# A change to a kernel

A Trainium2 kernel in raw Bass. Each change is traced through the code before it is run; then its result is given, and at the end why.

## The inputs

From the reference program:

~~~python
D_MODEL = 1024
BATCH = 1
SEQ = 512
DEPTH = 1
CHUNK = 64
LEFT_CHUNKS = 8
BAND = (LEFT_CHUNKS + 1) * CHUNK
ATT_HEADS = 8
ATT_HEAD_DIM = 64
ATT_WIDTH = ATT_HEADS * ATT_HEAD_DIM
MAX_REL = 128
LRU_WIDTH = D_MODEL
LRU_BLOCKS = 16
LRU_BLOCK = LRU_WIDTH // LRU_BLOCKS
CONV_WIDTH = 4
LRU_C = 8.0
D_FF = 2816
N_SUB = 3
EPS = 1e-6
PROJ_SIZES = (ATT_WIDTH, ATT_WIDTH, ATT_WIDTH, LRU_WIDTH, LRU_WIDTH, D_MODEL, D_MODEL)
PROJ_WIDTH = sum(PROJ_SIZES)
DEPTH_2 = 2
GRID_W = 64
CTX_LEN = 256
HEAD_DIM = 64
ROPE_FREQS = HEAD_DIM // 4
ROPE_THETA = 10000.0
Q_BLOCK = 128
ATTN_SCALE = HEAD_DIM ** -0.5
FOURIER_GROUP_DIM = 64
FOURIER_GROUPS = (3 * D_MODEL // 8) // FOURIER_GROUP_DIM
FOURIER_WIDTH = FOURIER_GROUPS * FOURIER_GROUP_DIM
DIFF_HEADS = D_MODEL // 256
DIFF_QK_WIDTH = DIFF_HEADS * 2 * HEAD_DIM
DIFF_V_DIM = 2 * HEAD_DIM
DIFF_V_WIDTH = DIFF_HEADS * DIFF_V_DIM
GQA_Q_HEADS = D_MODEL // 128
GQA_GROUP = 4
GQA_KV_HEADS = GQA_Q_HEADS // GQA_GROUP
N_MOD = 6
def setup_inputs(seed=0):
    out = dict(first_inputs(seed))
    for name, value in second_inputs(seed + 1).items():
        if name != "x":
            out[name + "_2"] = value
    return out
def setup_inputs(seed=0):
    import zlib
    import numpy as np
    out = dict(_drawn_inputs(seed))
    spreads = {}
    factors = {'norm_post': 3.062,
     'conv_b': 3.051,
     'lru_ba': 8.0,
     'lru_bx': 8.0,
     'b_mod_2': 2.752,
     'g_pre_mix_2': 7.346,
     'g_post_mix_2': 7.45,
     'g_pre_mlp_2': 6.726,
     'g_post_mlp_2': 7.8,
     'q_norm_2': 8.0,
     'k_norm_2': 8.0,
     'diff_lambda_2': 3.195,
     'diff_subln_2': 8.0,
     'conv_dw_bias_2': 8.0,
     'conv_ln_g_2': 8.0,
     'conv_ln_b_2': 25.245}
    for name, (base, spread) in spreads.items():
        noise = np.random.default_rng([zlib.crc32(name.encode()), seed]).standard_normal(out[name].shape)
        drawn = base * np.exp(spread * noise) if base else spread * noise
        out[name] = __import__('jax').numpy.asarray(drawn.astype(out[name].dtype))
    for name, factor in factors.items():
        out[name] = (out[name] * factor).astype(out[name].dtype)
    return out
~~~

## The kernel

This version passes the check below. Parts that the changes do not touch are left out, as marked.

~~~python
from contextlib import ExitStack, contextmanager
import math
import numpy as np
import concourse.bass as bass
from concourse import mybir
F32 = mybir.dt.float32
F32R = mybir.dt.float32r
ACT = mybir.ActivationFunctionType
ALU = mybir.AluOpType
AX = mybir.AxisListType
P = 128
D = 1024
KD = D // P
L = 512
LC = 256
TT = L + LC
# ... lines 17 to 20 left out
PANEL = 2048
# ... lines 22 to 26 left out
def tiles_of(w, rows, cols):
    part = w[rows, :][:, cols] if not isinstance(cols, slice) else w[rows, cols]
# ... lines 29 to 50 left out
    up = [[up_gu(wgu, c, 0), up_gu(wgu, c, 1)] for c in range(n)]
# ... lines 52 to 56 left out
def mlp_panels(w1, w2):
    n = FF2 // CW
    out = cols_panels(w1, 0, CW)
    for c in range(1, n):
        out += cols_panels(w1, c * CW, (c + 1) * CW) + [tiles_of(w2, slice((c - 1) * CW, c * CW), slice(0, D))]
    return out + [tiles_of(w2, slice(FF2 - CW, FF2), slice(0, D))]
def dft_panels(n):
    a = 2 * np.pi * (np.outer(np.arange(n), np.arange(n)) % n) / n
    m = (np.concatenate([np.cos(a), -np.sin(a)], axis=1) / math.sqrt(64 * n)).astype(np.float32)
    return [full(tiles_of(m, slice(r, r + 2 * P), slice(0, 2 * n))) for r in range(0, n, 2 * P)]
# ... lines 67 to 83 left out
def rope_tables():
# ... lines 85 to 87 left out
    cos = np.concatenate([np.cos(a) for a in ang for _ in range(2)])
# ... lines 89 to 97 left out
class Counts:
# ... lines 99 to 106 left out
    def up(self, kind, key=None, by=1):
        s = self.sem(kind)
        self.count[kind] += by
        if key is not None:
            self.name(kind, key, kind, self.count[kind])
        return s, by
# ... lines 113 to 118 left out
    def at(self, kind, key, plus=0):
        if self.known is None:
            return self.sem(kind), 1
        sem_kind, v = self.known[(kind, key)]
        out = v + plus
        assert not isinstance(out, int) or out > 0, (kind, key, plus)
        return self.sem(sem_kind), out
    @contextmanager
    def loop(self, eng, n):
        before = dict(self.count)
# ... lines 129 to 136 left out
PAR = {n: sum(m for _, m in PAR_SIZES[:i]) for i, (n, _) in enumerate(PAR_SIZES)}
NPAR = sum(m for _, m in PAR_SIZES)
CST_SIZES = [("ident", 128), ("block", 128), ("dft64", 256)]
CST = {n: sum(m for _, m in CST_SIZES[:i]) for i, (n, _) in enumerate(CST_SIZES)}
NCST = sum(m for _, m in CST_SIZES)
N_FFN = 3 * (FF1 // CW)
N_MLP = 2 * (FF2 // CW)
class Mlp:
    def __init__(self, name, gated, T, first, mod0, mods):
        self.name, self.gated, self.T, self.p0, self.mod0 = name, gated, T, first, mod0
# ... lines 147 to 150 left out
        self.lead, self.half, self.trips = mods
# ... lines 152 to 154 left out
    def panel(self, c):
        return self.p0 + self.UP + (c - 1) * (self.UP + 1)
    def lead_mods(self, n):
        return self.mod0 + sum(self.lead[:n]), self.lead[n]
    def loop_mods(self, u):
        return self.mod0 + sum(self.lead) + u * self.half, self.half
class Rows:
    def __init__(self, tag, T):
        self.tag, self.rows, self.units = tag, [], []
        for t in range(4):
            for half in ((None,) if tag == "d" else (0, 1)):
                for g in range(1 if T <= L else 2):
                    self.units.append((t, half, g))
                    for i in (range(4) if g == 0 else range(4, 6)):
                        js = (0, 1) if half is None else (half,)
                        self.rows.append((len(self.units) - 1, i, js, 0 if g == 0 else L, TT))
        self.steps = [(r, j) for r, row in enumerate(self.rows) for j in row[2]]
# ... lines 172 to 174 left out
    def first_steps(self):
        return self.steps[:self.lead]
    def next_steps(self, r):
        n = len(self.steps) // len(self.rows)
        return self.steps[self.lead + n * r:self.lead + n * (r + 1)]
    def __getitem__(self, r):
        n, i, js, k0, k1 = self.rows[r]
        return self.units[n], i, js, k0, k1
    def unit(self, n):
        return self.units[n]
    def unit_no(self, r):
        return self.rows[r][0]
    def unit_start(self, r):
        return r == 0 or self.rows[r - 1][0] != self.rows[r][0]
    def unit_end(self, r):
        return r == len(self.rows) - 1 or self.rows[r + 1][0] != self.rows[r][0]
    def slot(self, j):
# ... lines 192 to 200 stand in the diff
        q = "dq" if self.tag == "d" else "gq"
        if g == 1 and self.tag == "d":
            return "ctx_kept", X(q, t)
        return "roped", X(q, t)
def program(nc, ctx, io, C, first, n_panels, stop):
    sem, up, at, known = C.sem, C.up, C.at, C.known
# ... lines 207 to 209 left out
    whi = sb("whi", [2, PANEL], F32R)
    wlo = sb("wlo", [2, PANEL], F32R)
# ... lines 212 to 274 left out
    with ExitStack() as s:
# ... lines 276 to 279 left out
        with ExitStack() as s2:
            qh = sb("qh", [2, L], F32R, s2)
            pr2 = sb("pr2", [2, 2, TT], F32, s2)
# ... lines 283 to 285 left out
            with ExitStack() as s3:
                kh2 = sb("kh2", [TT], F32R, s3)
                ql = sb("ql", [2, L], F32R, s3)
        with ExitStack() as s2:
            ch = sb("ch", [4, TT], F32R, s2)
            cl = sb("cl", [4, TT], F32R, s2)
            with ExitStack() as s3:
                aq = sb("aq", [4, TT], F32, s3)
# ... lines 294 to 323 left out
    def lin(a, b, i):
        return a if i is None else i * b + a
    raw_loaded = [sem("raw_loaded0"), sem("raw_loaded1")]
    mod_loaded = [sem("mod_loaded0"), sem("mod_loaded1")]
    hi_ready, lo_ready, panel_used = sem("hi_ready"), sem("lo_ready"), sem("panel_used")
    mod_read, mod_used = sem("mod_read"), sem("mod_used")
    first = {**{n: 10 ** 6 for n in ("mix1", "ffn2", "mix2", "mlp1", "mix3", "mlp2")}, **first}
    MLPS = {"ffn1": Mlp("ffn1", True, L, first["ffn1"], 8, ((2, 2), 3, 4)),
            "ffn2": Mlp("ffn2", True, L, first["ffn2"], 36, ((), 2, 5)),
            "mlp1": Mlp("mlp1", False, TT, first["mlp1"], 56, ((), 2, 7)),
            "mlp2": Mlp("mlp2", False, L, first["mlp2"], 84, ((), 0, 7))}
    LAYER, TOKENS = {"mix2": 0, "mix3": 1}, {"mix2": TT, "mix3": L}
# ... lines 336 to 340 left out
    LAST_UNIT = {(st, tag): len(ROWS(st, tag).units) - 1 for st in LAYER for tag in "dg"}
    SCORE_ORDER, TURN_ORDER = (2, 0, 1, 3), (1, 3, 0, 2)
    head_bank = lambda u, w: (3 * (u % 2) + (1, 2, 1, 0)[w - 1], 3 * P if w == 1 else 0)
    def split_keys(st, tag, t):
        if tag == "g":
# ... lines 346 to 355 stand in the diff
        "n0": (None, (L, 0, 8, ("norm_pre", 0))),
        "n1": ((L, 16, 0.5, ("norm_post", 0)), (L, 24, 32, ("norm_pre", 8))),
        "n2": ((L, 40, 1.0, ("norm_post", 8)), (L, 48, 56, ("norm_pre", 16))),
        "n3": ((L, 64, 0.5, ("norm_post", 16)), (TT, l0, l0 + 8, ("g_pre_mix", 0))),
# ... lines 360 to 365 left out
    OUT_BANK = lambda T, half, t: 4 * half + t if T <= L else (6 * half + t) % 8
# ... lines 367 to 386 left out
    def next_panel(norm):
        return first[NEXT[norm]]
# ... lines 389 to 395 left out
    def _(sp):
# ... lines 397 to 413 left out
    def _(pool):
        def in_quarters(s):
            for q in range(4):
                c = slice(q * PANEL // 4, (q + 1) * PANEL // 4)
                ins = pool.tensor_tensor(wlo[:, s, c], raw[:, s, c], whi[:, s, c].bitcast(F32), ALU.subtract)
# ... lines 419 to 435 left out
        for st in [s for s in ORDER if s in NORMS and NORMS[s][0]]:
# ... lines 437 to 440 left out
    def _(act):
        already_split = set()
        def split(p, i=None, by=0):
            if p >= n_panels or (i is None and p in already_split):
# ... lines 445 to 447 left out
            if p >= 2:
                act.wait_ge(panel_used, lin(p - 1, by, i))
            act.activation(whi[:, p % 2, :], raw[:, p % 2, :], ACT.Copy).then_inc(hi_ready, 1)
# ... lines 451 to 463 left out
        def gate_rows(st, banks):
            for g, _ in groups(NORMS[st][0][0]):
                b = banks[2 * g]
                act.wait_ge(*at("gate_sums", (st, g)))
                ins = act.activation(grow[:, g, :], ps[:, b:b + 2, :].rearrange("p a n -> p (a n)"), ACT.Copy)
                ins.then_inc(*up("gate_row", (st, g)))
            C.name("gate_rows", st, *C.labels[("gate_row", (st, g))])
        def norm(st, finish=None):
# ... lines 472 to 487 left out
        def norm_tail(st):
# ... lines 489 to 503 left out
            else:
                for t in TILES(L):
                    act.wait_ge(*at("x_turned", t))
                    act.activation(xout[:, t, :, :].rearrange("p k n -> p (k n)"), ps[:, LAST_BANKS[t]:LAST_BANKS[t] + 2, :].rearrange("p a n -> p (a n)"),
                                   ACT.Copy).then_inc(*up("out_kept", t))
        def mlp(m):
# ... lines 510 to 512 left out
            def units(c, p, i=None, mods=(0, 0)):
                for n in range(2):
# ... lines 515 to 518 left out
                    if m.gated or n == 1:
                        act.wait_ge(panel_used, lin(p + (n if m.gated else 0) + 1, m.per_trip, i))
# ... lines 521 to 529 left out
                    if c >= 2:
                        act.wait_ge(panel_used, lin(down_panel(m, c - 2) + 1, m.per_trip, i))
                    elif i is not None:
                        act.wait_ge(panel_used, lin(p, m.per_trip, i))
                    act.activation(dhi[:, c % 2, n, 0:T], tmp[:, n, 0:T], ACT.Copy).then_inc(*up("hid_hi"))
# ... lines 535 to 553 left out
        for t in TILES(L):
# ... lines 555 to 558 left out
            act.activation(x[:, t, :], ps[:, b:b + 2, :].rearrange("p a n -> p (a n)"), ACT.Copy).then_inc(*up("x_kept", t))
# ... lines 560 to 564 left out
        def keep_half(st, t, half):
            act.wait_ge(*at("y_half", (st, half, t)))
            act.activation(yt[:, t, half * 512:half * 512 + 512], ps[:, OUT_BANK(NORMS[st][0][0], half, t), :], ACT.Copy)\
               .then_inc(*up("y", (st, t) if half else (st, t, "first")))
# ... lines 569 to 576 left out
        def mix1():
            p0 = first["mix1"]
# ... lines 579 to 583 left out
            for r in range(4):
                p = p0 + 2 * r
                split(p + 1)
                for n in range(2):
# ... lines 588 to 592 left out
                    act.activation(xpad[:, n, 3:3 + L], ps[:, n, :], ACT.Copy).then_inc(*up("xcopy", (r, n)))
# ... lines 594 to 613 left out
            p = p0 + 8
            act.wait_ge(*at("rec", (3, 1)))
            for a in range(2):
                split(p + a + 1)
                for n in range(2):
                    act.wait_ge(*at("out", (p + a, n)))
                    act.activation(qf[:, 2 * a + n, :], ps[:, 2 * a + n, :], ACT.Copy).then_inc(*up("q", 2 * a + n))
            split(p + 3)
            split(p + 4)
            for a in range(2):
                split(p + 5 + a)
                for t in range(4):
                    act.wait_ge(*at("out", (p + 4 + a, t)))
                    c = (t % 2) * 512 + a * CW
                    act.activation(x[:, 4 + t // 2, c:c + CW], ps[:, t + 4 * a, 0:CW], ACT.Copy).then_inc(*up("v", (a, t)))
# ... lines 629 to 638 left out
            def keep_transposed(u):
                for j in TURN_ORDER:
# ... lines 641 to 644 left out
                    act.activation(pt[:, u % 2, j, j * P:L], ps[:, b, c:c + L - j * P], ACT.Copy).then_inc(*up("pt", (u, j)))
# ... lines 646 to 657 left out
            for k in range(KD):
                act.activation(bhi[:, k, :], y[:, k, 0:L], ACT.Copy).then_inc(*up("bhi", ("rec", k)))
            for j in range(2):
                p = p0 + 14 + 7 * j
                for b, q in (("a", p), ("r", p + 3)):
                    for a in range(2):
                        split(q + a + 1)
                        for n in range(2):
                            t = 2 * a + n
                            act.wait_ge(*at("out", (q + a, n)))
                            prev = ("a" if b == "r" else "r", j if b == "r" else j - 1)
                            if prev[1] >= 0:
                                act.wait_ge(*at("merged", (prev[1], prev[0], t)))
# ... lines 671 to 674 left out
            for t in range(4, 6):
                b = 4 + 2 * (t % 2)
                act.wait_ge(*at("ctx_in", t))
                act.activation(x[:, t, :], ps[:, b:b + 2, :].rearrange("p a n -> p (a n)"), ACT.Copy).then_inc(*up("ctx_turned", t))
                C.name("x_new", ("n3", t), *C.labels[("ctx_turned", t)])
            p = p0 + 28
            act.wait_ge(panel_used, p)
            for k in range(KD):
                act.wait_ge(*at("merged", (k // 4, "r", k % 4)))
                act.activation(bhi[:, k, :], y[:, k, 0:L], ACT.Copy).then_inc(*up("bhi", ("out", k)))
            last_halves("n2", L, p)
        def mix2(st):
            X = lambda *k: (st,) + k
            l, T, p0 = LAYER[st], TOKENS[st], first[st]
            norm_before = "n3" if l == 0 else "n5"
            panel = [p0]
# ... lines 691 to 693 left out
            def keep_hi(tag, nt, dst, src):
                for k in range(nt):
                    act.wait_ge(*at("ready", X(tag, k)))
                    act.activation(dst[:, k, 0:T], src(k), ACT.Copy).then_inc(*up("c_hi", X(tag, k)))
# ... lines 698 to 709 left out
            def keep_conv(n):
                act.wait_ge(*at("conv", X(n)))
                act.activation(vp[:, n, 0:T], cv[:, 0:T], ACT.Copy).then_inc(*up("conv_kept", X(n)))
            def row_exp(rows, r, j):
# ... lines 714 to 718 left out
                b = rows.bank(r, j)
                s = ps[:, b:b + 2, :].rearrange("p a n -> p (a n)")[:, k0:k1] if k0 == 0 else ps[:, b, 0:k1 - k0]
                act.activation(pr2[:, r % 2, rows.slot(j), 0:k1 - k0], s, ACT.Exp, bias=small[:, c:c + 1],
                               accum_out=small[:, c + 4:c + 5]).then_inc(*up("exp", X(rows.tag, r, j)))
# ... lines 723 to 744 stand in the diff
                o = slice(0, P) if half is None else slice(64 * half, 64 * half + 64)
                a, b = GROUPS[g]
                act.wait_ge(*at("pv", X(rows.tag, uno)))
                act.wait_ge(*at("q_lo", X(rows.tag, uno, 1 if half is None else half)))
                act.activation(aq[o, t, a:b], ps[o, 6 + uno % 2, 0:b - a], ACT.Copy).then_inc(*up("kept", X(rows.tag, uno)))
            def attention(rows):
                for step in rows.first_steps():
# ... lines 752 to 760 stand in the diff
                        keep_output(rows, r - 1)
                    u, i, js, k0, k1 = rows[r]
                    act.wait_ge(*at("tr", X(rows.tag, r)))
                    if rows.unit_start(r) and rows.unit_no(r) >= 1:
                        act.wait_ge(*at("pv", X(rows.tag, rows.unit_no(r) - 1)))
# ... lines 766 to 768 left out
                    act.activation(pt2[:, 0:n, q0:q0 + P], src, ACT.Copy).then_inc(*up("pt", X(rows.tag, r)))
                    for step in steps[1 if rows.tag == "d" else 0:]:
# ... lines 771 to 775 left out
            def head_squares(tag, src, T, source, free):
                act.wait_ge(*at(*source))
                act.wait_ge(*at(*free))
                act.activation(pr2[:, 0, 0, 0:T], src, ACT.Square).then_inc(*up("hsq", X(tag)))
# ... lines 780 to 784 left out
            act.dma_start(pr2[:, 0, 0, 0:256], io["lv"][:, l, :]).then_inc(*up("lv", st, 16))
            act.wait_ge(*at("lv_sums", st))
            act.activation(small[:, 66:68], small[:, 64:66], ACT.Exp).then_inc(*up("lv_exp", st))
            for a in range(2):
                next_split()
                for n in range(2):
                    act.wait_ge(*at("out", (panel[0] - 1, n)))
                    act.wait_ge(*at("roped", X("dk", 2 * a + n)))
                    act.activation(dk[:, 2 * a + n, L:TT], ps[:, 2 * (2 * a + n) % 4 + 1, 0:LC], ACT.Copy)\
# ... lines 794 to 797 left out
            for a in range(2):
                next_split()
                for n in range(2 if T > L else 0):
                    act.wait_ge(*at("roped", X("dq", 2 * a + n)))
# ... lines 802 to 808 stand in the diff
                    act.wait_ge(*at("out", (panel[0] - 1, t)))
                    act.activation(dv[:, t, a * CW:(a + 1) * CW], ps[:, DV_BANK[t], 0:CW], ACT.Copy).then_inc(*up("dv", X(a, t)))
            act.wait_ge(panel_used, panel[0])
            act.wait_ge(*at("ctx_kept", X("dk", 3)))
            key_hi("d", 3)
            attention(rows)
            for t in range(4):
                head_norm(("sub", t), aq[:, t, 0:T], T, ("kept", X("d", rows.last_unit_of(t))),
                          ("hsum", X(("sub", t - 1))) if t else ("tr", X("d", len(rows) - 1)))
            keep_hi("d", 4, ch, lambda k: aq[:, k, 0:T])
            gates("d", 0)
            gates("d", 1)
            act.wait_ge(*at("out", (p0 + 11, 3)))
            act.dma_start(rope[:, :, :], io["rope"]).then_inc(*up("rope2", st, 16))
            next_split()
            head_squares(("gk", 0), wide(0, TT), TT, ("out", (panel[0] - 1, 0)), ("out", (p0 + 11, 3)))
            for t in range(6):
                act.wait_ge(*at("out", (panel[0] - 1, 1 + t)))
                act.activation(gv[:, t, :], ps[:, GV_BANK[t], 0:P], ACT.Copy).then_inc(*up("gv", X(t)))
# ... lines 828 to 831 left out
                    t = 2 * a + n
                    head_norm(("gq", t), wide(GQ_BANK[t], T), T, ("out", (panel[0] - 1, n)),
                              ("hsum", X(("gq", t - 1) if t else ("gk", 0))))
            rows = ROWS(st, "g")
# ... lines 836 to 842 stand in the diff
            keep_hi("g", 4, ch, lambda k: aq[:, k, 0:T])
            gates("g", 0)
            gates("g", 1)
            for n in range(3):
# ... lines 847 to 849 left out
            for a in range(2):
                next_split()
                for n in range(2 - a):
# ... lines 853 to 858 left out
                    act.activation(uf_tile[t][:, 0:T], wide(2 * t % 4, T), ACT.Copy).then_inc(*up("uf", X(t)))
            keep_conv(0)
            for g, (a, b) in groups(T):
                for t in range(a // P, b // P):
# ... lines 863 to 867 left out
                    act.activation(fh[:, t % 2, :], wide(2 * (t % 2), TT), ACT.Copy).then_inc(*up("fh", X(t)))
                for f in range(3):
                    act.wait_ge(*at("mixed", X(g, f)))
                    act.activation(ch[:, f, a:b], ps[:, 4 + f, 0:b - a], ACT.Copy).then_inc(*up("yf_hi", X(g, f)))
# ... lines 872 to 884 left out
            act.wait_ge(panel_used, panel[0])
# ... lines 886 to 888 left out
            act.wait_ge(panel_used, panel[0])
            for k in range(KD):
                act.wait_ge(*at("gated", X("c", k // 4, k % 4)))
                act.activation(mh[:, k, 0:T], y[:, k, 0:T], ACT.Copy).then_inc(*up("c_hi", X("out", k)))
# ... lines 893 to 898 left out
        for n, st in enumerate(ORDER):
# ... lines 900 to 909 left out
    def _(dve):
        def chain(ins):
            ins.then_inc(*up("chain", ("n", C.count.get("chain", 0))))
            dve.wait_ge(sem("chain"), C.count["chain"])
# ... lines 914 to 943 left out
        def prepare(st):
# ... lines 945 to 952 left out
            if post:
                T, tg, factor, (gain, j) = post
                for g, _ in groups(T):
                    dve.scalar_tensor_tensor(v[:, g, :], mods[:, tg:tg + KD, g], factor,
                                             pcol(gain, j, KD), ALU.mult, ALU.mult).then_inc(*up("gate_col", (st, g)))
            if pre:
                T, _, tsc, (gain, j) = pre
                for g, _ in groups(T):
                    dve.scalar_tensor_tensor(v[:, 2 + g, :], mods[:, tsc:tsc + KD, g], 1.0,
                                             pcol(gain, j, KD), ALU.add, ALU.mult).then_inc(*up("scale_col", (st, g)))
        def norm_stats(st, finish=None):
# ... lines 964 to 987 left out
        def norm_low(st):
            pre = NORMS[st][1]
            if pre:
                T = pre[0]
                for k in range(KD):
                    dve.wait_ge(*at("hf", (st, k, groups(T)[-1][0])))
                    dve.tensor_tensor(hlo[:, k, 0:T], hf[:, k % 3, 0:T],
                                      hhi[:, k, 0:T].bitcast(F32), ALU.subtract).then_inc(*up("h_lo", (st, k)))
        def mlp(m):
# ... lines 997 to 999 left out
            for t in TILES(T):
                for half in range(2):
                    dve.memset(yt[:, t, half * 512:half * 512 + 512], 0.0).then_inc(*up("added"))
            def units(c, i=None, mods=(0, 0)):
                for n in range(2):
# ... lines 1005 to 1015 left out
                    dve.tensor_tensor(dlo[:, c % 2, n, 0:T], tmp[:, n, 0:T],
                                      dhi[:, c % 2, n, 0:T].bitcast(F32), ALU.subtract).then_inc(*up("hid_lo"))
            def add(c, o, i=None):
                if o < O - 1:
                    dve.wait_ge(*at("down", ("start", st), lin((O - 1) * c + o + 1, 2 * (O - 1), i)))
                else:
                    dve.wait_ge(panel_used, lin(down_panel(m, c) + 1, m.per_trip, i))
# ... lines 1023 to 1070 left out
        def mix1():
# ... lines 1072 to 1110 left out
            p = first["mix1"] + 8
            dve.wait_ge(*at("rec", (3, 1)))
            for half in range(2):
                o = 64 * (1 - half)
                chain(dve.memset(qm[o:o + 64, half, :], 0.0))
# ... lines 1116 to 1118 left out
            def one_head(u):
                if u >= 2:
                    dve.wait_ge(*at("scores", (u - 2, 3)))
# ... lines 1122 to 1124 left out
            def biased_max(u):
                dve.wait_ge(*at(f"bias{u % 2}", u))
                chain(dve.memset(bias[0:64, u % 2, 192:256], float(np.finfo(np.float32).min)))
                for i in range(4):
                    dve.wait_ge(*at("scores", (u, i)))
# ... lines 1130 to 1144 left out
            def normalise(u):
                s = slice(40 + 4 * (u % 2), 44 + 4 * (u % 2))
# ... lines 1147 to 1151 left out
            def keep(u):
# ... lines 1153 to 1155 left out
                hi, lo = hhi[o:o + 64, 2 * t:2 * t + 2, L:TT], hlo[o:o + 64, 2 * t:2 * t + 2, L:TT]
                chain(dve.tensor_copy(hi, src))
                dve.tensor_tensor(lo, src, hi.bitcast(F32), ALU.subtract).then_inc(*up("att", u))
# ... lines 1159 to 1172 left out
            for k in range(KD):
                dve.wait_ge(*at("bhi", ("rec", k)))
                dve.tensor_tensor(blo[:, k, :], y[:, k, 0:L], bhi[:, k, :].bitcast(F32), ALU.subtract).then_inc(*up("blo", ("rec", k)))
            for j in range(2):
                p = first["mix1"] + 14 + 7 * j
# ... lines 1178 to 1189 left out
            for k in range(KD):
                dve.wait_ge(*at("bhi", ("out", k)))
                dve.tensor_tensor(blo[:, k, :], y[:, k, 0:L], bhi[:, k, :].bitcast(F32), ALU.subtract).then_inc(*up("blo", ("out", k)))
        def mix2(st):
            X = lambda *k: (st,) + k
            l, T, p0 = LAYER[st], TOKENS[st], first[st]
            lam_init = 0.8 - 0.6 * math.exp(-0.3 * l)
            swap = [(i + 16) % 32 for i in range(32)]
            def turn(tag, t, src, dst, scratch, rope_event, factor=None):
                dve.wait_ge(*at(rope_event, st))
                chain(dve.stream_shuffle(scratch, src, swap))
                if factor is None:
# ... lines 1202 to 1216 left out
            def keep_lo(tag, nt, dst, hi, src):
                for k in range(nt):
                    dve.wait_ge(*at("c_hi", X(tag, k)))
                    dve.tensor_tensor(dst[:, k, 0:T], src(k), hi[:, k, 0:T].bitcast(F32), ALU.subtract)\
# ... lines 1221 to 1233 left out
                        dve.wait_ge(*at("bank_read", X(tag, j, t)))
                        dve.tensor_tensor(y[:, k, 0:T], y[:, k, 0:T], gate2[:, t, 0:T], ALU.add).then_inc(*up("gated", X(tag, j, t)))
            def key_lo(tag, t):
                src = dk[:, t, :] if tag == "d" else gk[:, 0, :]
# ... lines 1238 to 1252 stand in the diff
                dve.wait_ge(*at("scores", X(rows.tag, r, j)))
                if r >= 2:
                    dve.wait_ge(*at("exp", X(rows.tag, r - 2, rows[r - 2][2][-1])))
                b = rows.bank(r, j)
                s = ps[:, b:b + 2, :].rearrange("p a n -> p (a n)")[:, k0:k1] if k0 == 0 else ps[:, b, 0:k1 - k0]
                dve.tensor_reduce(small[:, c:c + 1], s, AX.X, ALU.max, negate=True).then_inc(*up("nmax", X(rows.tag, r, j)))
            def row_probs(rows, r):
# ... lines 1260 to 1264 left out
                if len(js) == 2:
                    chain(dve.tensor_scalar(pr2[:, r % 2, 1, 0:n], pr2[:, r % 2, 1, 0:n], small[:, c + 1:c + 2],
                                            small[:, 48:49], ALU.mult, ALU.mult))
                    dve.scalar_tensor_tensor(pr2[:, r % 2, 0, 0:n], pr2[:, r % 2, 0, 0:n], small[:, c:c + 1],
                                             pr2[:, r % 2, 1, 0:n], ALU.mult, ALU.add).then_inc(*up("probs", X(rows.tag, r)))
                else:
# ... lines 1271 to 1302 stand in the diff
            dve.tensor_reduce(small[:, 64:66], v[:, :, 0, :], AX.X, ALU.add).then_inc(*up("lv_sums", st))
            dve.wait_ge(*at("lv_exp", st))
            chain(dve.tensor_tensor(small[:, 48:49], small[:, 67:68], small[:, 66:67], ALU.subtract))
            chain(dve.tensor_scalar(small[:, 48:49], small[:, 48:49], -lam_init, None, ALU.add))
            chain(dve.tensor_scalar(small[:, 50:51], pcol("q_norm", l), SCALE, None, ALU.mult))
            chain(dve.tensor_scalar(small[:, 49:50], pcol("subln", l), 1.0 - lam_init, None, ALU.mult))
            for t in range(4):
                dve.wait_ge(*at("out", (p0 + t // 2, t % 2)))
                turn("dk", t, ps[:, 2 * t % 4, :], dk[:, t, 0:L], pr2[:, 1, t % 2, 0:L], "rope")
            for t in range(3):
                key_lo("d", t)
            for t in range(4):
                dve.wait_ge(*at("out", (p0 + 2 + t // 2, t % 2)))
                turn("dq", t, ps[:, 2 * t % 4, :], aq[:, t, 0:L], pr2[:, 1, t % 2, 0:L], "rope", SCALE)
# ... lines 1317 to 1319 left out
            for t in range(4):
                head_norm(("sub", t), T, P, aq[:, t, 0:T], small[:, 49:50], aq[:, t, 0:T], 2 * (t % 2), "subbed",
                          ("sub", t - 1) if t else None)
                C.name("ready", X("d", t), *C.labels[("subbed", X(("sub", t)))])
            keep_lo("d", 4, cl, ch, lambda k: aq[:, k, 0:T])
            merge("d", 0, p0 + 8)
            merge("d", 1, p0 + 8)
            pg = p0 + 12
            def normed_and_turned(tag, t, bank, sum_bank, T, gain, dst):
# ... lines 1329 to 1332 left out
                turn(tag, t, dst[:, 0:L], dst[:, 0:L], pr2[:, 1, t % 2, 0:L], "rope2")
            normed_and_turned("gk", 0, 0, 6, TT, pcol("k_norm", l), gk[:, 0, :])
            for t in range(4):
                normed_and_turned("gq", t, GQ_BANK[t], 6, T, small[:, 50:51], aq[:, t, 0:T])
# ... lines 1337 to 1339 left out
            keep_lo("g", 4, cl, ch, lambda k: aq[:, k, 0:T])
# ... lines 1341 to 1380 left out
            for g, (a, b) in groups(T):
                for t in range(a // P, b // P):
                    dve.wait_ge(*at("fh", X(t)))
                    dve.tensor_tensor(fl[:, t % 2, :], wide(2 * (t % 2), TT), fh[:, t % 2, :].bitcast(F32), ALU.subtract)\
                       .then_inc(*up("fl", X(t)))
                    taps(1, 4 + 27 * t // (T // P), 4 + 27 * (t + 1) // (T // P))
                for f in range(3):
                    dve.wait_ge(*at("yf_hi", X(g, f)))
                    dve.tensor_tensor(cl[:, f, a:b], ps[:, 4 + f, 0:b - a], ch[:, f, a:b].bitcast(F32), ALU.subtract)\
# ... lines 1390 to 1396 left out
            for n in range(3):
                dve.tensor_tensor(vp[:, n, 0:T], vp[:, n, 0:T], cv[:, 0:T], ALU.subtract).then_inc(*up("centred", X(n)))
# ... lines 1399 to 1411 left out
            for k in range(KD):
                dve.wait_ge(*at("c_hi", X("out", k)))
                dve.tensor_tensor(ml[:, k, 0:T], y[:, k, 0:T], mh[:, k, 0:T].bitcast(F32), ALU.subtract)\
# ... lines 1415 to 1421 left out
        for st in ORDER:
# ... lines 1423 to 1434 left out
    def _(pe):
# ... lines 1436 to 1480 left out
        def gate_rows(st, banks, reader=None):
# ... lines 1482 to 1503 left out
        def mlp(m):
# ... lines 1505 to 1513 left out
            def first_ups():
                pe.wait_ge(lo_ready, m.p0 + 1)
                for k in range(KD):
                    pe.wait_ge(*at("h_lo", (pre, k)))
                    for n in range(1 if m.gated else 2):
                        for h in range(2 if m.gated else H):
                            ins = up_product(m.p0, n, h, k)
                        if k == KD - 1:
                            if m.gated or n == 1:
                                ins.then_inc(panel_used, 1)
# ... lines 1524 to 1526 left out
                if m.gated:
                    pe.wait_ge(lo_ready, m.p0 + 2)
# ... lines 1529 to 1531 left out
                    ins.then_inc(panel_used, 1)
            def ups(c, p, i=None):
                for n in range(2):
# ... lines 1535 to 1541 left out
                    if m.gated or n == 1:
                        ins.then_inc(panel_used, 1)
                    else:
                        ins.then_inc(*up("up_first"))
            def down(c, p, i=None):
                pe.wait_ge(lo_ready, lin(p + 1, m.per_trip, i))
                pe.wait_ge(*at("hid_lo", ("start", st), lin(2 * c + 2, 4, i)))
                for o in range(O):
                    tok, half = slice(o // 2 * P, (o // 2 + 1) * P), o % 2
# ... lines 1551 to 1559 left out
                ins.then_inc(panel_used, 1)
# ... lines 1561 to 1584 left out
        def ended(ins, p, n, last):
            if last:
                ins.then_inc(panel_used, 1)
# ... lines 1588 to 1590 left out
        def project(p, kt, cw, src, T, banks, events, ready=None, whole=True, more=None):
# ... lines 1592 to 1605 left out
            for n in range(cw // P):
# ... lines 1607 to 1609 left out
                for h, (a, b) in enumerate(spans(T)):
                    for k in range(kt):
                        if ready and n == 0 and h == 0:
                            pe.wait_ge(*at(*ready(k)))
                        hi, lo = src(k, a, b)
# ... lines 1615 to 1627 left out
        def out_product(st, T, p, src, ready):
            gate_rows(st, (6, 7, 6, 7), reader=True)
            for half in range(2):
                for rows in range(2):
                    q = p + 2 * half + rows
                    pe.wait_ge(lo_ready, q + 1)
                    for t in TILES(T):
                        bank = OUT_BANK(T, half, t)
                        if rows == 0:
                            claim([bank], ("y", (st, t) if half else (st, t, "first")))
                        for k in range(4):
                            kk = 4 * rows + k
                            if half == 0 and t == 0:
                                pe.wait_ge(*at(*ready(kk)))
                            ins = tri(ps[:, bank, :], src(kk, t * P, (t + 1) * P), wtile(q, 4, 512, k, 0, 512), kk == 0, kk == KD - 1)
                        if rows == 1 and t < T // P - 1:
                            ins.then_inc(*up("y_half", (st, half, t)))
                    ins.then_inc(panel_used, 1)
                C.name("y_half", (st, half, T // P - 1), "panel_used", q + 1)
        def mix1():
            p0 = first["mix1"]
            free.clear()
            for r in range(4):
                p = p0 + 2 * r
# ... lines 1652 to 1663 left out
            p = p0 + 8
# ... lines 1665 to 1670 left out
            def scores(u):
                pe.wait_ge(*at("qm", u))
                pe.wait_ge(*at("k", u // 2))
                for i in SCORE_ORDER:
# ... lines 1675 to 1679 left out
                    if i != 2:
                        ins.then_inc(*up("scores", (u, i)))
                C.name("scores", (u, 2), *C.labels[("scores", (u, 0))])
# ... lines 1683 to 1701 left out
            scores(0)
            scores(1)
            for u in range(HEADS):
# ... lines 1705 to 1707 left out
                if u + 2 < HEADS:
                    scores(u + 2)
# ... lines 1710 to 1714 left out
            for j in range(2):
                p = p0 + 14 + 7 * j
# ... lines 1717 to 1733 left out
            out_product("n2", L, p0 + 28, lambda k, a, b: (bhi[:, k, a:b], blo[:, k, a:b]), lambda k: ("blo", ("out", k)))
        def mix2(st):
            X = lambda *k: (st,) + k
            l, T, p = LAYER[st], TOKENS[st], first[st]
# ... lines 1738 to 1754 left out
            def head_sum(tag, T, bank, weights):
                pe.wait_ge(*at("hsq", X(tag)))
                claim(range(bank, bank + len(spans(T))), ("hms", X(tag)))
                for h, (a, b) in enumerate(spans(T)):
                    ins = pe.matmul(ps[:, bank + h, 0:b - a], weights, pr2[:, 0, 0, a:b], start=True, stop=True)
                ins.then_inc(*up("hsum", X(tag)))
            def row_scores(rows, r, j):
                u, i, js, k0, k1 = rows[r]
                if rows.unit_start(r):
                    pe.wait_ge(*at("k_lo", X(rows.tag, u[0] if rows.tag == "d" else 0)))
# ... lines 1765 to 1771 stand in the diff
                ins.then_inc(*up("scores", X(rows.tag, r, j)))
            def weigh(rows, r, values, last_value):
                u, i, js, k0, k1 = rows[r]
                uno, (a, b), n = rows.unit_no(r), GROUPS[u[2]], (k1 - k0) // P
                if uno == 0:
                    pe.wait_ge(*at(*last_value))
                pe.wait_ge(*at("pt", X(rows.tag, r)))
                claim([6 + uno % 2], ("kept", X(rows.tag, uno)))
                for k in range(n):
                    ins = pe.matmul(ps[:, 6 + uno % 2, 0:b - a], values(u, k0 // P + k), pt2[:, k, 0:b - a],
                                    start=(k == 0), stop=(k == n - 1))
                ins.then_inc(*up("pv", X(rows.tag, uno)))
            def attention(rows, values, last_value):
                for step in rows.first_steps():
                    row_scores(rows, *step)
                for r in range(len(rows)):
# ... lines 1788 to 1794 left out
                    for k in range((k1 - k0) // P):
                        ins = pe.transpose(ps[:, 4 + k // 4, (k % 4) * P:(k % 4 + 1) * P],
                                           pr2[:, r % 2, 0, k * P:(k + 1) * P], const("ident"))
# ... lines 1798 to 1844 left out
            for g, (a, b) in groups(T):
                t0, t1, n = a // P, b // P, b - a
                over_group(t0)
                for t in range(t0, t1):
# ... lines 1849 to 1853 left out
                    for f in range(3):
                        if t == t0:
                            claim([4 + f], ("yf_lo", X(g, f)))
                        for part in range(2):
                            c = f * CW + part * P
                            ins = tri(ps[:, 4 + f, 0:n], (fh[:, t % 2, c:c + P], fl[:, t % 2, c:c + P]),
                                      wtile(p, 2, 2 * n, (t - t0) % 2, part * n, n), t == t0 and part == 0, t == t1 - 1 and part == 1)
                        if t == t1 - 1 and f < 2:
                            ins.then_inc(*up("mixed", X(g, f)))
                    if (t - t0) % 2 == 1:
                        ins.then_inc(panel_used, 1)
                        p += 1
                        C.name("slot_read", X(t), "panel_used", p)
                        if t == t1 - 1:
                            C.name("mixed", X(g, 2), "panel_used", p)
# ... lines 1869 to 1900 left out
        for st in ORDER:
# ... lines 1902 to 1911 left out
def lay_out(v):
    v = {k: np.asarray(a) for k, a in v.items()}
    first, panels = {}, []
    def stage(name, ps):
        first[name] = len(panels)
# ... lines 1917 to 1952 left out
    half = np.kron(np.eye(2), np.ones((64, 64)))
# ... lines 1954 to 1966 left out
def build(nc, shapes, first, stop=99, known=None):
# ... lines 1968 to 1973 left out
def kernel(**inputs):
    import concourse.bacc as bacc
    from concourse.bass_utils import run_bass_kernel_spmd
    arrays, first = lay_out(inputs)
# ... lines 1978 to 1980 left out
    build(nc, shapes, first, known=counts)
    r = run_bass_kernel_spmd(nc, [arrays], core_ids=[0])
    return np.ascontiguousarray(r.results[0]["outT"].T)[None]
~~~

## The check

Each version is built for the chip and then run in the instruction-level simulator with its race detector on. The run must end, and the outputs must be finite and agree with the reference within bounds. A version can fail by a data race, a semaphore race, a deadlock, NaN or inf, wrong values, a read of memory that it has not written, or a refusal by the build. The simulator fills memory that was never written with NaN and refuses most reads of bytes that still belong to an earlier tile. The race detector takes semaphore waits and drains, with what follows from them, as order. Queue order serves between TensorE's matmuls and transposes, except in the row-tile case below; on another engine it does not order a compute instruction's write after an earlier compute instruction's read, whatever the distance. It also counts as data races, when nothing orders them, two engines on one PSUM bank and 32-partition quadrant, reads included; two matmuls from different row tiles of one tiling mode into one bank and quadrant; and two Pool instructions in which different Q7 cores both read or both write the same 16 partitions, the cores being counted from each operand's start partition. A wait on an engine's compute instruction covers its earlier compute instructions. Most reads of SBUF or PSUM bytes last written under another tensor's name are refused, padding included.

## Change 1, to the kernel above

~~~diff
--- before.py
+++ after.py
@@ -192,9 +192,15 @@
         return j if self.tag == "d" else 0
     def bank(self, r, j):
         return 2 * (j if self.tag == "d" else r % 2)
-    def last_row_with(self, n, j):
-        found = [r for r in range(len(self.rows)) if self.rows[r][0] < n and j in self.rows[r][2]]
+    def halves(self, n):
+        half = self.units[n][1]
+        return (0, 1) if half is None else (half,)
+    def last_reader(self, n, j):
+        found = [r for r in range(len(self.rows)) if self.rows[r][0] in range(n % 2, n, 2) and j in self.rows[r][2]]
         return found[-1] if found else None
+    def prepared_at(self, r):
+        n = self.rows[r][0] + 1
+        return n if self.unit_start(r) and n < len(self.units) else None
     def last_unit_of(self, t):
         return max(n for n, u in enumerate(self.units) if u[0] == t)
     def query_event(self, X, t, g):
@@ -346,10 +352,13 @@
             return whi[:, (first[st] + 16) % 2, 0:TT], gkl[:, :]
         hi = (kh01[:, 0, :], kh01[:, 1, :], kh2[:, :], whi[:, (first[st] + 7) % 2, 0:TT])[t]
         return hi, kl[:, t, :]
-    def split_query(st, tag):
+    def split_query(st, tag, n):
+        slot = (first[st] + (7 if tag == "d" else 16)) % 2
+        in_two = lambda ap: ap.rearrange("p (a n) -> p a n", a=2)
+        hi = in_two(whi[:, slot, TT:TT + 2 * L]) if n % 2 else qh[:, :, :]
         if tag == "d":
-            return qh[:, :, :], ql[:, :, :]
-        return qh[:, :, :], wlo[:, (first[st] + 16) % 2, 0:2 * L].rearrange("p (a n) -> p a n", a=2)
+            return hi, in_two(wlo[:, slot, 0:2 * L]) if n % 2 else ql[:, :, :]
+        return hi, in_two(wlo[:, slot, 2 * L * (n % 2):2 * L * (n % 2) + 2 * L])
     ROW_COL = lambda r, j: 72 + 8 * (r % 2) + j
     l0, l1 = 2 * NM1, 2 * (NM1 + NM2)
     NORMS = {
@@ -723,22 +732,19 @@
             def key_hi(tag, t):
                 src = dk[:, t, :] if tag == "d" else gk[:, 0, :]
                 act.activation(split_keys(st, tag, t)[0], src, ACT.Copy).then_inc(*up("k_hi", X(tag, t)))
-            def query_hi(rows, r, j):
-                uno = rows.unit_no(r)
+            def query_hi(rows, uno):
                 t, half, g = rows.unit(uno)
                 a, b = GROUPS[g]
-                prev = rows.last_row_with(uno, j)
-                if prev is not None:
-                    act.wait_ge(*at("scores", X(rows.tag, prev, j)))
-                else:
-                    act.wait_ge(*at("q_masks", X(rows.tag)))
-                act.wait_ge(*at(*rows.query_event(X, t, g)))
-                o = slice(64 * j, 64 * j + 64)
-                act.activation(split_query(st, rows.tag)[0][o, j, 0:b - a], aq[o, t, a:b], ACT.Copy).then_inc(*up("q_hi", X(rows.tag, uno, j)))
-            def first_queries(rows):
-                for r, j in rows.first_steps():
-                    if rows.unit_start(r):
-                        query_hi(rows, r, j)
+                hi, _ = split_query(st, rows.tag, uno)
+                for j in rows.halves(uno):
+                    prev = rows.last_reader(uno, j)
+                    if prev is not None:
+                        act.wait_ge(*at("scores", X(rows.tag, prev, j)))
+                    else:
+                        act.wait_ge(*at("q_masks", X(rows.tag, uno % 2)))
+                    act.wait_ge(*at(*rows.query_event(X, t, g)))
+                    o = slice(64 * j, 64 * j + 64)
+                    act.activation(hi[o, j, 0:b - a], aq[o, t, a:b], ACT.Copy).then_inc(*up("q_hi", X(rows.tag, uno, j)))
             def keep_output(rows, r):
                 uno = rows.unit_no(r)
                 t, half, g = rows.unit(uno)
@@ -752,9 +758,8 @@
                     row_exp(rows, *step)
                 for r in range(len(rows)):
                     steps = rows.next_steps(r)
-                    for q, j in steps:
-                        if rows.unit_start(q):
-                            query_hi(rows, q, j)
+                    if rows.prepared_at(r):
+                        query_hi(rows, rows.prepared_at(r))
                     if rows.tag == "d" and steps:
                         row_exp(rows, *steps[0])
                     if r >= 1 and rows.unit_end(r - 1):
@@ -802,7 +807,7 @@
                     act.activation(aq[:, 2 * a + n, L:TT], ps[:, 2 * (2 * a + n) % 4 + 1, 0:LC], ACT.Copy, scale=SCALE)\
                        .then_inc(*up("ctx_kept", X("dq", 2 * a + n)))
             rows = ROWS(st, "d")
-            first_queries(rows)
+            query_hi(rows, 0)
             for a in range(2):
                 next_split()
                 for t in range(6):
@@ -836,7 +841,7 @@
             act.wait_ge(panel_used, panel[0])
             act.wait_ge(*at("roped", X("gk", 0)))
             key_hi("g", 0)
-            first_queries(rows)
+            query_hi(rows, 0)
             attention(rows)
             for t in range(4):
                 C.name("ready", X("g", t), *C.labels[("kept", X("g", rows.last_unit_of(t)))])
@@ -1238,15 +1243,22 @@
                 hi, lo = split_keys(st, tag, t)
                 dve.wait_ge(*at("k_hi", X(tag, t)))
                 dve.tensor_tensor(lo, src, hi.bitcast(F32), ALU.subtract).then_inc(*up("k_lo", X(tag, t)))
-            def query_lo(rows, r, j):
-                uno = rows.unit_no(r)
+            def query_lo(rows, uno):
                 t, half, g = rows.unit(uno)
                 a, b = GROUPS[g]
-                hi, lo = split_query(st, rows.tag)
-                o = slice(64 * j, 64 * j + 64)
-                dve.wait_ge(*at("q_hi", X(rows.tag, uno, j)))
-                dve.tensor_tensor(lo[o, j, 0:b - a], aq[o, t, a:b], hi[o, j, 0:b - a].bitcast(F32), ALU.subtract)\
-                   .then_inc(*up("q_lo", X(rows.tag, uno, j)))
+                hi, lo = split_query(st, rows.tag, uno)
+                for j in rows.halves(uno):
+                    o = slice(64 * j, 64 * j + 64)
+                    dve.wait_ge(*at("q_hi", X(rows.tag, uno, j)))
+                    dve.tensor_tensor(lo[o, j, 0:b - a], aq[o, t, a:b], hi[o, j, 0:b - a].bitcast(F32), ALU.subtract)\
+                       .then_inc(*up("q_lo", X(rows.tag, uno, j)))
+            def query_masks(rows, n):
+                for part in split_query(st, rows.tag, n):
+                    for half in range(2):
+                        o = slice(64 * (1 - half), 64 * (1 - half) + 64)
+                        ins = dve.tensor_copy(part[o, half, :], pr2[o, 0, 1, 0:L])
+                ins.then_inc(*up("q_masks", X(rows.tag, n)))
+                dve.wait_ge(*at("q_masks", X(rows.tag, n)))
             def row_max(rows, r, j):
                 u, i, js, k0, k1 = rows[r]
                 c = ROW_COL(r, j)
@@ -1271,32 +1283,27 @@
                     dve.tensor_scalar(pr2[:, r % 2, 0, 0:n], pr2[:, r % 2, 0, 0:n], small[:, c:c + 1], None, ALU.mult)\
                        .then_inc(*up("probs", X(rows.tag, r)))
             def attention(rows):
+                chain(dve.memset(pr2[:, 0, 1, 0:L], 0.0))
                 if rows.tag == "g":
                     dve.wait_ge(panel_used, p0 + 15)
-                chain(dve.memset(pr2[:, 0, 1, 0:L], 0.0))
-                for part in split_query(st, rows.tag):
-                    for half in range(2):
-                        o = slice(64 * (1 - half), 64 * (1 - half) + 64)
-                        ins = dve.tensor_copy(part[o, half, :], pr2[o, 0, 1, 0:L])
-                ins.then_inc(*up("q_masks", X(rows.tag)))
-                dve.wait_ge(*at("q_masks", X(rows.tag)))
+                query_masks(rows, 0)
                 if rows.tag == "g":
                     key_lo("g", 0)
-                for r, j in rows.first_steps():
-                    if rows.unit_start(r):
-                        query_lo(rows, r, j)
+                query_lo(rows, 0)
+                if rows.tag == "d":
+                    dve.wait_ge(panel_used, p0 + 6)
+                query_masks(rows, 1)
                 if rows.tag == "d":
                     key_lo("d", 3)
                 for step in rows.first_steps():
                     row_max(rows, *step)
                 for r in range(len(rows)):
                     steps = rows.next_steps(r)
-                    for q, j in steps:
-                        if rows.unit_start(q):
-                            query_lo(rows, q, j)
                     row_probs(rows, r)
                     for step in steps:
                         row_max(rows, *step)
+                    if rows.prepared_at(r):
+                        query_lo(rows, rows.prepared_at(r))
             dve.wait_ge(*at("lv", st))
             v = pr2[:, 0, 0, 0:256].rearrange("p (a b d) -> p a b d", a=2, b=2)
             chain(dve.tensor_tensor(v[:, :, 0, :], v[:, :, 0, :], v[:, :, 1, :], ALU.mult))
@@ -1765,7 +1772,7 @@
                     pe.wait_ge(*at("q_lo", X(rows.tag, rows.unit_no(r), j)))
                 b = rows.bank(r, j)
                 claim([b, b + 1] if k1 - k0 > L else [b], ("exp", X(rows.tag, r, j)))
-                q = [part[:, j, (i % 4) * P:(i % 4 + 1) * P] for part in split_query(st, rows.tag)]
+                q = [part[:, j, (i % 4) * P:(i % 4 + 1) * P] for part in split_query(st, rows.tag, rows.unit_no(r))]
                 hi, lo = split_keys(st, rows.tag, u[0])
                 for n, (c0, c1) in enumerate(GROUPS if k0 == 0 else GROUPS[1:]):
                     ins = tri(ps[:, b + n, 0:c1 - c0], q, (hi[:, c0:c1], lo[:, c0:c1]), True, True)
~~~

### Trace

1. Hunks in order.
   - `Rows`: `last_row_with` becomes `halves`, `last_reader` (units of one parity) and `prepared_at` (unit n+1, at the first row of unit n).
   - `split_query` takes the unit number. Odd units get `whi[:, slot, 768:1792]`, with lo in `wlo[:, slot, 0:1024]` for "d" and `wlo[:, slot, 1024:2048]` for "g".
   - ACT: `query_hi` handles a whole unit. It is called once before attention, then at `prepared_at(r)` ahead of the row's `row_exp` calls.
   - DVE: `query_lo` handles a whole unit, and `query_masks(rows, n)` is split out. The `pr2` memset moves ahead of the "g" panel wait, "d" gains `panel_used, p0 + 6`, and `query_lo` moves to the end of the row's iteration.
   - PE: the `q` operands are picked by unit number.

2. Do the new slices fit? 768 + 1024 = 1792 ≤ 2048 in `whi`; the `wlo` slices end at 1024 and 2048. `rearrange("p (a n) -> p a n", a=2)` gives [128, 2, 512], the shape of `qh`. Key hi in `whi[:, slot, 0:TT]` ends at 768, so it is disjoint. Both tensors are F32R, as PE and the copies had before.

3. Is the slot free in "d"? Slot (p0+7)%2 last held panel p0+5, the second dv panel. DVE runs `dve.wait_ge(panel_used, p0 + 6)` before `query_masks(rows, 1)`, which covers every panel up to p0+5. PE used that panel after `lo_ready`, so the earlier writers are covered too. ACT's write to the odd hi buffer waits for `q_masks` of parity 1. Panel p0+6 lies in the other slot. Panel p0+7 cannot be split before attention ends, since key 3 already occupies that slot's `whi`; its lo part subtracts `whi`, so it follows the split. Could the wait at p0+6 itself block? ACT needs `q_masks` of parity 0 before its dv work, and DVE issues that mask earlier. No cycle there.

4. Is the slot free in "g"? Slot (p0+16)%2 held p0+14, and `panel_used, p0 + 15` precedes both `query_masks` calls. The memset moved ahead of this wait touches `pr2[:, 0, 1, 0:L]`. Those bytes may have been under `ch`/`cl`, which are allocated in a sibling stack. DVE has by then turned "gk" after `rope2`, whose DMA ACT issues only after `("out", (p0 + 11, 3))`, so PE's merge reads are over. The zeros are then written and read under `pr2`. That move is ordered.

5. Masks and reuse. `query_masks` ends by waiting for its own last instruction, and its count rises once per call, so d0, d1, g0, g1 have distinct values. The memset is chained before the copies. For a later unit n, `range(n % 2, n, 2)` finds the last row that read the same buffer and half. "g" with T = 768: unit 4 is (1, half 0, g 0), its earlier same-half reader is unit 0, and ACT waits for that unit's last score. Unit 2 writes half 1 for the first time and waits on the mask. Columns outside a half stay zero. The lo write follows `q_hi`, hence the same score. These dependencies close.

6. Now the order in `attention`, for st = "mix2", T = 768. The rows of "d" are unit 0: rows 0–3; unit 1 (g = 1): rows 4, 5; unit 2: rows 6–9; unit 3: rows 10, 11. `prepared_at` gives unit 1 at r = 0, unit 2 at r = 4, unit 3 at r = 6. A context unit has only two rows, so unit 2 is prepared two rows before its start. How far ahead do the steps run?

7. The lines that set `self.lead` (172–174) are left out. Printed lines bound it.
   - The removed `first_queries` filtered `rows.first_steps()` by `rows.unit_start(r)`, which only does work if the lead reaches a row other than row 0.
   - ACT runs `row_exp(rows, *steps[0])` of "d" before the `tr` wait of row r, and the rest after it. For "d" that fits steps (r+1, 1) and then (r+2, 0): the second writes `pr2[:, r % 2, ...]`, which row r's transposes read, so it must follow `tr`. That is a lead of three steps.
   - For "g" every step comes after `tr`, which fits row r+2 in `pr2[:, r % 2]`, a lead of two rows, with scores in banks `2 * (r % 2)`.

   So the evidence is that the steps reach row r+2 in both kinds, though the constant itself is unseen.

8. Run "d" by hand on DVE.
   - r = 0: `row_probs(0)`, `row_max(1, 1)`, `row_max(2, 0)`, then `query_lo` of unit 1. Unit 1 starts at row 4, first needed at r = 2. Fine.
   - r = 2: `row_max(3, 1)`, `row_max(4, 0)`; unit 1 is ready.
   - r = 3: `row_max(4, 1)`, `row_max(5, 0)`. Fine.
   - r = 4: the steps are (5, 1) and (6, 0). The new order is `row_probs(rows, r)`, then `for step in steps: row_max(rows, *step)`, and only then `query_lo(rows, rows.prepared_at(r))` for unit 2.

   `row_max(6, 0)` begins with `dve.wait_ge(*at("scores", X(rows.tag, r, j)))`. Row 6 is a unit start, so PE's `row_scores` first executes `pe.wait_ge(*at("q_lo", X(rows.tag, rows.unit_no(r), j)))` for unit 2, half 0. The only increment of that event sits behind the DVE wait in the same queue. Nothing else supplies it.

9. Could an earlier call have made unit 2's lo part? `query_lo(rows, 0)` before the loop makes unit 0, r = 0 makes unit 1, and r = 1..3 return None from `prepared_at`. No. Could an earlier count satisfy the wait? `at` takes the recorded count for that key, which is beyond what has been issued. The removed loop had `query_lo` ahead of `row_probs` and `row_max` in the iteration, which avoided this.

10. The same in "g" of "mix2": unit 1 is rows 4, 5, unit 2 starts at row 6, and the step at r = 4 is row 6. With a two-row lead it blocks identically. In "mix3", T = 512, all units have four rows, so the next unit is prepared four rows ahead and nothing blocks. ACT is unaffected, because its `query_hi` stays before its `row_exp`; it would finish unit 2's hi and then stand at an exp whose maximum never comes.

11. Weighing. Buffers, masks, panel slots and reuse waits close. The riskiest order is DVE's `row_max` ahead of `query_lo` for units that follow a two-row unit. With steps reaching two rows ahead, DVE waits for a score that PE withholds until DVE's later subtraction, on every schedule. Only a lead of a single row in both kinds would escape, and the filter in `first_queries` and ACT's placement of the exps speak against it. The forecast is a deadlock in the first "mix2" attention, around row 4.

Verdict before the run: it deadlocks (chance of passing: 12 in 100).

### Result

The version deadlocked.

~~~text
DeadlockException: Deadlock detected!
simulate(): machine quiescent with 9 timeline(s) still parked — deadlock:
  Core 0: PE waits for DVE, DVE waits for PE.
  The program has branches, so an instruction said to be still to come may never run.
  Core 0: PE is stuck at I-14327 (EventSemaphore, just before kernel.py:1444): sm_q_lo (Sem190) is 4 and must be >= 5. DVE I-6019 (TensorTensor, kernel.py:1253) would add 1, but comes 2 instructions after I-6016, where DVE is stuck; 43 more instructions would add to it.
  Core 0: DVE is stuck at I-6016 (EventSemaphore, just before kernel.py:1270): sm_scores (Sem189) is 36 and must be >= 37. PE I-14333 (Matmult, kernel.py:1446) would add 1, but comes 6 instructions after I-14327, where PE is stuck; 147 more instructions would add to it.
  Core 0: PL is stuck at I-193 (TensorTensor, kernel.py:427): sm_hi_ready (Sem104) is 105 and must be >= 106. ACT I-1770 (Activation, kernel.py:459) would add 1, but comes 153 instructions after I-1532, where ACT is stuck; 98 more instructions would add to it.
  Core 0: ACT is stuck at I-1532 (EventSemaphore, just before kernel.py:755): sm_pv (Sem169) is 8 and must be >= 9. PE I-14342 (Matmult, kernel.py:1788) would add 1, but comes 13 instructions after I-14327, where PE is stuck; 35 more instructions would add to it.
  Core 0: SP is stuck at I-248
~~~

## Trying a fix

Step 8 found it. DVE I-6016 is the "d" `row_max(6, 0)`, needing sm_scores 37; PE I-14327 withholds that score until sm_q_lo reaches 5, which DVE I-6019, the `query_lo` of unit 2, would supply. The repair must put that subtraction ahead of the row's `row_max` steps.

~~~diff
--- before.py
+++ after.py
@@ -1301,8 +1301,8 @@
                     steps = rows.next_steps(r)
                     row_probs(rows, r)
+                    if rows.prepared_at(r):
+                        query_lo(rows, rows.prepared_at(r))
                     for step in steps:
                         row_max(rows, *step)
-                    if rows.prepared_at(r):
-                        query_lo(rows, rows.prepared_at(r))
             dve.wait_ge(*at("lv", st))
             v = pr2[:, 0, 0, 0:256].rearrange("p (a b d) -> p a b d", a=2, b=2)
~~~

At r = 4 the `query_lo` of unit 2 needs only `q_hi`, which ACT issues before the `keep_output` where it was stuck. PE can then score row 6 and DVE takes its maximum; "g" closes alike. Counts and buffers stay as they were. The remaining risk is a race in the second query buffer or its panel slot that the deadlock hid; the trace's steps 3 to 5 argue against one. Chance of passing: 88 in 100.

The patched version passed the check.

The pass confirms that the cycle is gone and that both attentions of "mix2" and "mix3" run through with the second query buffer; no race hid behind the deadlock. It does not show that "g" would have blocked before, and the patched version was not run on a chip. The patch cures the fault. The "must" above is too strict: in "d" the subtraction had to come before `row_max(6, 0)`, not before `row_max(5, 1)`. The patch adds no wait and keeps `query_lo` behind `row_probs`; it gives up only having the row's maxima taken ahead of that subtraction. No other printed place needs mending.

## Why change 1 failed

A queue cannot pass its own wait to reach the increment on which that wait depends through another engine. The rule follows from the code: DVE runs its instructions in order, and PE's `row_scores` waits for `q_lo` at a unit's start. Before the change, DVE's loop put `query_lo` ahead of `row_probs` and `row_max`. On a chip. It would hang too: the Trainium skill's page "Debugging Trainium Hangs" lists unsatisfiable semaphore waits as a cause (not run).

The trace in hindsight. Step 8 decided it, and steps 6 and 9 hold with it.

Step 7's three-step lead for "d" was inferred from ACT's order, the constant being left out. The message bears it out: a lead of two steps would not reach row 6 at r = 4, and a lead of four would stop ACT at row 6's exp.

Step 10 is false in "then stand at an exp whose maximum never comes": ACT passed the exp of row 5, half 1 and stopped in `keep_output` of unit 0, at its wait for `pv`. Its "blocks identically" for "g" was never reached, and the pass of the patched version does not test it.

Step 5 is loose in "Columns outside a half stay zero": `query_masks` zeroes the 64 partitions of the other half, over all columns of that half's slot, and those partitions stay zero.

To carry over. When work for the next unit moves within a software-pipelined loop, run the loop over the shortest unit and check that on each queue the increment stands before any wait that needs it through another engine.
